# A change to a kernel

A Trainium2 kernel in raw Bass. Each change is traced through the code before it is run; then its result is given, and at the end why.

## The inputs

From the reference program:

~~~python
D_MODEL = 1024
BATCH = 1
SEQ = 512
DEPTH = 1
N_META = 16
BLOCK = 128
PAD = BLOCK - N_META
WINDOW = 128
A_HEADS = 8
A_KV_HEADS = 2
A_HEAD_DIM = 64
B_HEADS = 8
B_HEAD_DIM = 64
B_Q_RANK = 256
B_KV_RANK = 128
IDX_HEADS = 4
IDX_DIM = 64
TOPK_MAX = 256
N_BUCKETS = 32
MAX_DISTANCE = 128
TOTAL_HEADS = A_HEADS + B_HEADS
D_FF = -(-8 * D_MODEL // (3 * 256)) * 256
EPS = 1e-6
NEG = -1e30
IN_WIDTHS = (A_HEADS * A_HEAD_DIM, A_KV_HEADS * A_HEAD_DIM, A_KV_HEADS * A_HEAD_DIM,
             B_Q_RANK, B_KV_RANK, IDX_HEADS * IDX_DIM, IDX_DIM, IDX_HEADS, 2 * D_MODEL)
IN_SPLITS = tuple(sum(IN_WIDTHS[:i + 1]) for i in range(len(IN_WIDTHS) - 1))
D_IN = sum(IN_WIDTHS)
HEAD_DIM = 64
A_HEADS_2 = D_MODEL // 256
A_V_DIM = 2 * HEAD_DIM
A_WIDTH = A_HEADS_2 * A_V_DIM
B_HEADS_2 = D_MODEL // 128
B_KV_HEADS = max(1, B_HEADS_2 // 4)
B_GROUP = B_HEADS_2 // B_KV_HEADS
B_WIDTH = B_HEADS_2 * HEAD_DIM
D_FF_2 = -(-8 * D_MODEL // (3 * 256)) * 256
VA_W = A_WIDTH
def setup_inputs(seed=0):
    out = dict(first_inputs(seed))
    for name, value in second_inputs(seed + 1).items():
        if name != "x":
            out[name + "_2"] = value
    return out
def setup_inputs(seed=0):
    import zlib
    import numpy as np
    out = dict(_drawn_inputs(seed))
    spreads = {}
    factors = {'b_gates': 8.0,
     'q_norm_g': 8.0,
     'kv_norm_g': 4.826,
     'idx_k_ln_g': 3.27,
     'idx_k_ln_b': 5.704,
     'sinks': 8.0,
     'norm_mix_2': 3.536,
     'lambda_q1_2': 8.0,
     'lambda_k1_2': 3.091,
     'subln_gain_2': 6.679,
     'sink_logits_2': 64.0,
     'norm_ffn_2': 4.061,
     'norm_final_2': 8.052,
     'lambda_q2_2': 8.0,
     'lambda_k2_2': 8.0}
    for name, (base, spread) in spreads.items():
        noise = np.random.default_rng([zlib.crc32(name.encode()), seed]).standard_normal(out[name].shape)
        drawn = base * np.exp(spread * noise) if base else spread * noise
        out[name] = jnp.asarray(drawn.astype(out[name].dtype))
    for name, factor in factors.items():
        out[name] = (out[name] * factor).astype(out[name].dtype)
    return out
~~~

## The kernel

This version passes the check below. Parts that the changes do not touch are left out, as marked.

~~~python
from contextlib import ExitStack
import numpy as np
import concourse.bass as bass
from concourse import mybir
F32 = mybir.dt.float32
F32R = mybir.dt.float32r
BF16 = mybir.dt.bfloat16
I32 = mybir.dt.int32
ACT = mybir.ActivationFunctionType
ALU = mybir.AluOpType
AX_X = mybir.AxisListType.X
P = 128
D = 1024
KD = D // P
SEQ = 512
# ... lines 16 to 21 left out
FPARTS = (8, 6, 8)
assert sum(FPARTS) * P == FF
NFH = max(FPARTS)
HD = 64
NH = 8
EPS = 1e-6
NEG = -1e30
TAKEN = -3e38
MASK = 1e30
TOPK = 128
BUCKETS = 32
QSCALE = HD ** -0.5
LAMBDA0 = 0.8 - 0.6
RSQRT_SEED = float(0x5F3759DF)
TOKEN_SUMS = (0, 1, 3, 2)
NEAR = 2 * P
LEN_A = NEAR + P - 1
LEN_B = NKEY + P - 1
WIN2 = 3 * P
DIST = 7 * P
HN_ROW = 576
GATES1_COL = 1476
def bucket(dist):
    exact = BUCKETS // 2
    d = np.maximum(dist, 1).astype(np.float32)
    span = np.float32(np.log(128 / exact))
    large = exact + (np.log(d / np.float32(exact)) / span * np.float32(BUCKETS - exact)).astype(np.int32)
    return np.where(dist < exact, dist, np.minimum(large, BUCKETS - 1))
def bucket_rows():
    out = []
    for length, far in ((LEN_A, P), (LEN_B, 1 << 20)):
        dist = (length - P) - np.arange(length)
        dead = (dist < 0) | (dist >= far)
        hot = np.zeros((BUCKETS + 1, length), np.float32)
        live = np.flatnonzero(~dead)
        hot[bucket(dist[live]), live] = 1.0
        hot[BUCKETS, dead] = 1.0
        out.append(hot)
# ... lines 60 to 66 stand in the diff
    return (l - 1) * sum(counts) + sum(counts[:part])
def gate_pairs(l, part):
    first = gate_pairs_before(l, part)
    return [(p, first + (p - GATE_PLAIN[part]) // 2) for p in range(GATE_PLAIN[part], FPARTS[part], 2)]
def pair_list(l, part):
    return [e for i, n in gate_pairs(l, part) for e in ((i, 2 * n, False), (i + 1, 2 * n + 1, True))]
def before_part(l, part):
    return (l - 1) * sum(FPARTS) + sum(FPARTS[:part])
FPAIRS = FF // P // 2
def first_pair(part):
    return sum(FPARTS[:part]) // 2
def tile_col(part, i):
    return (first_pair(part) + i // 2 + FPAIRS * (i % 2)) * P
def hid_slot(part, i):
    return i // 2 + FPARTS[part] // 2 * (i % 2)
def summed_pairs(part):
    return first_pair(part) + GATE_PLAIN[part] // 2, first_pair(part) + FPARTS[part] // 2
def down_before(l, part):
    return KD * (3 * l - 3 + part)
SUM_DMAS = 16
SUMS_AT = {1: (0, 2, 3, 4, 5, 6, 8, 12, 14), 2: (0, 4, 8, 12, 12, 14, 16, 20, 24)}
PHASES = [("kv1", 4, KD, 1), ("bq1", 2, KD, 1), ("iq1", 2, KD, 1), ("aq1", 4, KD, 2), ("uq1", 4, 2, 1),
          ("gates1", 2 * KD, KD, 1), ("br1", 2 * KD, 4, 1), ("out1", KD, KD, 1),
          *feed_forward(1),
          ("kv2", 10, KD, 1), ("qa2", 4, KD, 1), ("qb2", 4, KD, 2),
          ("gates2", 2 * KD, KD, 1), ("br2", 2 * KD, 4, 1), ("out2", KD, KD, 1),
          *feed_forward(2)]
KC = {n: kc for n, _, kc, _ in PHASES}
PAIRS = {n: s // 2 for n, s, _, _ in PHASES}
LOADS = {n: d for n, _, _, d in PHASES}
PAIR0, LOAD0, AFTER = {}, {}, {}
_pairs = _loads = 0
for _i, (_n, _s, _kc, _d) in enumerate(PHASES):
    PAIR0[_n], LOAD0[_n] = _pairs, _loads
    AFTER[_n] = PHASES[_i + 1][0] if _i + 1 < len(PHASES) else None
    _pairs += _s // 2
    _loads += _s // 2 * _d
POOL_LOW = ("iq1", "aq1", "uq1", "gates1", "qa2", "qb2", "gates2")
# ... lines 105 to 148 left out
def window2_units():
    for i in range(NB):
        lo, hi = max(i - 1, 0), min(i + 1, NB - 1)
        n = hi - lo + 1
        w, m, bias = (0, n * P, META + P) if i == 0 else (0, n * P, META) if i == 2 else (META, 0, 0)
        for h in PAIRED:
            yield i, h, lo, n * P, w, m, bias, [(lo + c, w + P * c) for c in range(n)]
# ... lines 156 to 183 left out
def build(nc, t, out):
    with ExitStack() as ctx:
# ... lines 186 to 326 left out
        ft, o = at("ft", [P, 5, SEQ], o)
# ... lines 328 to 375 left out
        lo = [sem(f"lo{b}") for b in range(2)]
        mm = [sem(f"mm{b}") for b in range(2)]
# ... lines 378 to 392 left out
        lg_mm, lg_taken, lg_used = [sem(n) for n in "lg_mm lg_taken lg_used".split()]
        sel_ok, top_ok = sem("sel_ok"), sem("top_ok")
        th_ok = [sem(f"th_ok{b}") for b in range(2)]
        ph = {}
        for n, unused in (("w1", "meta"), ("la", "es"), ("df", ""), ("w2", "")):
            ph[n] = {k: sem(f"{n}_{k}") for k in "s neg p pt ptx pv meta es on".split() if k != unused}
        oT_mm, o_hi, o_lo = [sem(n) for n in "oT_mm o_hi o_lo".split()]
        mix_ok, mix_hi, mix_lo, t_ok, hid_ok, hid_hi, hid_lo = [
            sem(n) for n in "mix_ok mix_hi mix_lo t_ok hid_ok hid_hi hid_lo".split()]
        h_sq, h_sq2, hg_hi, hg_lo = [sem(n) for n in "h_sq h_sq2 hg_hi hg_lo".split()]
        biasD_ok, biasW_ok, dist_ok, df_sum, y_sq = [
            sem(n) for n in "biasD_ok biasW_ok dist_ok df_sum y_sq".split()]
        recip_ok, kbm_ok = sem("recip_ok"), sem("kbm_ok")
        gate_rest_in, rest_hi = sem("gate_rest_in"), sem("rest_hi")
        hg_ok, xt_sum, xt_hi, xt_lo = [sem(n) for n in "hg_ok xt_sum xt_hi xt_lo".split()]
        sums_in, ws_hi, ws_lo = [sem(n) for n in "sums_in ws_hi ws_lo".split()]
        ws_in = [sem(f"ws_in{half}") for half in range(2)]
        acc_x, acc_y, out_x, out_y, out_z, gate_ok = [sem(n) for n in "acc_x acc_y out_x out_y out_z gate_ok".split()]
        upper_ok = sem("upper_ok")
        fin_gain, fin_rms, fin_out = sem("fin_gain"), sem("fin_rms"), sem("fin_out")
        last_mm, last_add, last_sq, last_sum_ok = sem("last_mm"), sem("last_add"), sem("last_sq"), sem("last_sum_ok")
        fin_t, fin_ok = [sem("fin_t0"), sem("fin_t1")], [sem("fin_ok0"), sem("fin_ok1")]
        block = ctx.enter_context(nc.Block())
        def by_rows(w, k0=0, kc=None):
            v = w.rearrange("(k p) n -> p k n", p=P)
            return v if kc is None else v[:, k0:k0 + kc, :]
        win1, win2 = by_rows(t["w_in"][0]), by_rows(t["w_in_2"][0])
        @block.sync
        def _(sp):
            def load(name, i, b, src, col, piece=0, width=P):
                kc = KC[name]
                slot = stage[:, b, 0:kc * P].rearrange("p (k n) -> p k n", k=kc)
                if piece == 0 and not (name == "kv1" and isinstance(i, int) and i == 0):
                    sp.wait_ge(lo[b], PAIR0[name] + i)
                sp.dma_start(slot[:, :, piece:piece + width], src[:, :, bass.ds(col, width)]).then_inc(w_in[b], 16)
# ... lines 428 to 433 stand in the diff
                sp.wait_ge(lo[1], PAIR0[name] + i)
                sp.dma_start(stage[:, 1, SEQ:2 * SEQ].rearrange("p (k n) -> p k n", n=P),
                             w[:, KD // 2:, (FPAIRS + pair) * P:(FPAIRS + pair + 1) * P]).then_inc(w_in[1], 16)
                if q:
                    sp.wait_ge(ws_lo, 2 * q)
                sp.dma_start(wsum[:, 2 * SEQ:].rearrange("p (k n) -> p k n", n=P), by_rows(w_sums[l, m, 1])[:, :, pair * P:(pair + 1) * P]).then_inc(ws_in[1], 16)
            def load_down(name, i, b, wd, part):
                n = FPARTS[part] // 2
                sp.wait_ge(lo[b], PAIR0[name] + i)
                for half in range(2):
                    rows_ = by_rows(wd, first_pair(part) + FPAIRS * half, n)
                    sp.dma_start(stage[:, b, half * n * P:(half + 1) * n * P].rearrange("p (k n) -> p k n", k=n),
                                 rows_[:, :, bass.ds(i * (2 * P) + b * P, P)]).then_inc(w_in[b], 16)
            kv_cols = (1024, 1408, 512, 640)
            XQ = D // 4
            for q in range(4):
                sp.dma_start(xin[:, :, q * XQ:(q + 1) * XQ], t["x"][0].rearrange("(n p) d -> p n d", p=P)[:, :, q * XQ:(q + 1) * XQ]).then_inc(x_in[q], 16)
                if q == 1:
                    load("kv1", 0, 0, win1, kv_cols[0])
            for name, n in ROWS[1:]:
                src = t[name].rearrange("a (k p) -> (a k) p", p=P) if len(t[name].shape) == 2 else t[name].rearrange("(k p) -> k p", p=P)
                sp.dma_start(rows[ROW[name]:ROW[name] + n, :], src).then_inc(rows_in, 16)
            load("kv1", 0, 1, win1, kv_cols[1])
            sp.dma_start(tab[0:BUCKETS, :], t["rel_bias"]).then_inc(tab_in, 16)
            sp.dma_start(hotA[:], t["hot_a"]).then_inc(tab_in, 16)
            sp.dma_start(hotB[:], t["hot_b"]).then_inc(tab_in, 16)
            for n in range(2, 4):
                load("kv1", 1, n % 2, win1, kv_cols[n])
            sp.dma_start(wuk[:], t["w_uk"][0].rearrange("c h d -> c (h d)")).then_inc(wuk_in, 16)
            sp.dma_start(wuv[:], t["w_uv"][0].rearrange("c h d -> c (h d)")).then_inc(wuk_in, 16)
            for n in range(2):
                load("bq1", 0, n, win1, 768 + n * P)
            for n in range(2):
                load("iq1", 0, n, win1, 1152 + n * P)
            for n in range(4):
                for half in range(2):
                    load("aq1", n // 2, n % 2, win1, (n + 4 * half) * HD, half * HD, HD)
            for n in range(4):
                load("uq1", n // 2, n % 2, by_rows(t["w_uq"][0]), n * P)
                if n == 1:
                    sp.dma_start(stage[:, 0, 2 * P:KD * P].rearrange("p (k n) -> p k n", n=P), win1[:, 2:KD, GATES1_COL:GATES1_COL + P]).then_inc(gate_rest_in, 16)
            def layer_rest(l, win, gates_at, wa, wb, wo, wg, wu, wd):
                if l == 1:
                    sp.wait_ge(lo[0], PAIR0["gates1"])
                    sp.dma_start(stage[:, 0, 0:2 * P].rearrange("p (k n) -> p k n", n=P), win[:, 0:2, gates_at:gates_at + P]).then_inc(w_in[0], 16)
                    load("gates1", 0, 1, win, gates_at + P)
                with sp.Fori(2 - l, PAIRS[f"gates{l}"]) as i:
                    for b in range(2):
                        load(f"gates{l}", i, b, win, i * (2 * P) + (gates_at + b * P))
                with sp.Fori(0, PAIRS[f"br{l}"]) as i:
                    load(f"br{l}", i, 0, by_rows(wa), i * P)
                    load(f"br{l}", i, 1, by_rows(wb), i * P)
                with sp.Fori(0, PAIRS[f"out{l}"]) as i:
                    for b in range(2):
                        load(f"out{l}", i, b, by_rows(wo), i * (2 * P) + b * P)
                for part, ab in enumerate("abc"):
                    f0 = sum(FPARTS[:part])
                    for i in range(GATE_PLAIN[part]):
# ... lines 492 to 499 stand in the diff
                        for b in range(2):
                            load_down(f"dn{l}{ab}", i, b, wd, part)
            layer_rest(1, win1, GATES1_COL, t["w_branch_a"][0], t["w_branch_b"][0], t["w_out"][0],
                       t["w_ffn_gate"][0], t["w_ffn_up"][0], t["w_ffn_down"][0])
            with sp.Fori(0, PAIRS["kv2"] - 1) as i:
                for b in range(2):
                    load("kv2", i, b, win2, i * (2 * P) + (512 + b * P))
            for b in range(2):
                load("kv2", PAIRS["kv2"] - 1, b, win2, 2048 + b * P)
            with sp.Fori(0, PAIRS["qa2"]) as i:
                for b in range(2):
                    load("qa2", i, b, win2, i * (2 * P) + b * P)
            for n in range(4):
                for half in range(2):
                    load("qb2", n // 2, n % 2, win2, 1536 + (n + 4 * half) * HD, half * HD, HD)
            layer_rest(2, win2, 2304, t["w_branch_a_2"][0], t["w_branch_b_2"][0], t["w_out_2"][0],
                       t["w_ff_gate_2"][0], t["w_ff_up_2"][0], t["w_ff_down_2"][0])
            for n in range(NB):
                by_vector, by_scalar = ((1, 1), (1, 3), (2, 4), (3, 5))[n]
                halves = ((by_vector, by_scalar),) if n % 2 == 0 else ((1, 2), (1, 3)) if n == 1 else ((3, 4), (3, 5))
                for half, (by_vector, by_scalar) in enumerate(halves):
                    sp.wait_ge(fin_ok[0], by_vector)
                    sp.wait_ge(fin_ok[1], by_scalar)
                    cols = slice(half * SEQ, D if len(halves) == 1 else (half + 1) * SEQ)
                    sp.dma_start(out[0, n * P:(n + 1) * P, cols], yout[:, n, cols]).then_inc(fin_out, 16)
            sp.wait_ge(fin_out, (NB + 2) * 16)
        @block.gpsimd
        def _(pool):
            own = Tally(pool, pool_own)
            own.link(pool.memset(ident[:], 0.0))
            own.link(pool.affine_select(out=ident[:], in_=ident[:], compare_op=ALU.not_equal, fill=1.0, base=0,
                                        pattern=[[-1, P]], channel_multiplier=1))
            own.link(pool.memset(mask, MASK))
            own.link(pool.memset(mine8[:], 1.0))
# ... lines 534 to 557 left out
            def low(name, i, b):
                pool.wait_ge(hi[b], PAIR0[name] + i + 1)
                n = KC[name] * P
                pool.tensor_tensor(wl[:, b, 0:n], stage[:, b, 0:n], wh[:, b, 0:n].bitcast(F32), ALU.subtract).then_inc(lo[b], 1)
            def low_pair(name, i):
                low(name, i, 0)
                low(name, i, 1)
            def sum_dmas(l, part, first, last):
# ... lines 566 to 568 left out
                second = slice((FPAIRS + t0) * P, (FPAIRS + t1) * P)
                upper, lower = slice(0, D // 2), slice(D // 2, D)
                for n in range(first, last):
# ... lines 572 to 575 left out
                    to, src = ((s12[upper, cols], w[upper, second]), (s43[lower, cols], w[upper, cols]),
                               (s12[lower, cols], w[lower, second]), (s43[upper, cols], w[lower, cols]),
                               (s12[upper, cols], w[lower, second]), (s43[lower, cols], w[upper, second]),
# ... lines 579 to 600 left out
            for i in range(PAIRS["gates1"]):
# ... lines 602 to 606 left out
                if i == 0:
                    low("gates1", i, 1)
# ... lines 609 to 617 left out
            def feed_sums(l):
                pool.wait_ge(xt_sum, 4 * l - 3)
# ... lines 620 to 622 left out
            for b in range(2):
                pool.wait_ge(mm[b], PAIR0["br1"])
# ... lines 625 to 661 left out
            low("qb2", 0, 0)
            bias_unit(0)
            low("qb2", 0, 1)
            bias_unit(1)
            low("qb2", 1, 0)
            bias_unit(2)
            low("qb2", 1, 1)
# ... lines 669 to 679 left out
            for u in range(2, 16):
# ... lines 681 to 683 left out
                elif u < 4:
# ... lines 685 to 693 left out
        def _(act):
# ... lines 695 to 698 left out
            def high(name, i, b):
                act.wait_ge(w_in[b], 16 * (LOAD0[name] + LOADS[name]) + i * (16 * LOADS[name]))
                if not (name == "kv1" and isinstance(i, int) and i == 0):
                    act.wait_ge(mm[b], PAIR0[name] + i)
                n = KC[name] * P
                act.activation(wh[:, b, 0:n], stage[:, b, 0:n], ACT.Copy).then_inc(hi[b], 1)
            def high_next(name, i, last):
                if not last:
                    high(name, i + 1, 0)
                elif AFTER[name]:
                    high(AFTER[name], 0, 0)
            def only_high(name):
# ... lines 711 to 713 left out
                elif PAIRS[name] > 2:
# ... lines 715 to 791 left out
            act.wait_ge(mm[0], PAIR0["uq1"])
            act.activation(wh[:, 0, 2 * P:KD * P], stage[:, 0, 2 * P:KD * P], ACT.Copy).then_inc(rest_hi, 1)
            act.wait_ge(w_in[0], 16 * (LOAD0["gates1"] + 1))
            act.wait_ge(mm[0], PAIR0["gates1"])
# ... lines 796 to 872 left out
            def branches(l):
                name, m0 = f"br{l}", (l - 1) * KD
                def pair(i, last):
# ... lines 876 to 878 left out
                    else:
                        act.wait_ge(w_in[0], 16 * (LOAD0[f"out{l}"] + 1))
                        act.activation(wh[:, 0, SEQ:2 * SEQ], stage[:, 0, SEQ:2 * SEQ], ACT.Copy).then_inc(rest_hi, 1)
                        act.wait_ge(mm[0], PAIR0[f"out{l}"])
# ... lines 883 to 896 left out
                    act.activation(hg[:, bass.ds(2 * i + b, 1), :], hT[:, bass.ds(2 * i + b, 1), :], ACT.Copy,
                                   scale=gvec[:, bass.ds(2 * i + (grow + b), 1)]).then_inc(hg_ok, 1)
                def pair(i, last):
                    high(name, i, 1)
                    chunk(i, 0)
                    high_next(name, i, last)
                    chunk(i, 1)
                with act.Fori(0, PAIRS[name] - 1) as i:
                    pair(i, False)
                pair(PAIRS[name] - 1, True)
            def sum_high(q, half):
                act.wait_ge(ws_in[half], 16 * (q + 1))
                if q:
                    act.wait_ge(acc_x, 3 * (q - 1) + 2 + half)
                cols = slice(half * KD * P, (half + 1) * KD * P)
                act.activation(wsh[:, cols], wsum[:, cols], ACT.Copy).then_inc(ws_hi, 1)
            def second_high(name, i):
                act.wait_ge(w_in[1], 16 * (LOAD0[name] + LOADS[name]) + i * (16 * LOADS[name]))
                act.wait_ge(mm[1], PAIR0[name] + i)
                act.activation(wh[:, 1, SEQ:2 * SEQ], stage[:, 1, SEQ:2 * SEQ], ACT.Copy).then_inc(hi[1], 1)
            def token_sum_high(l, n):
                act.wait_ge(xt_sum, 4 * (l - 1) + n + 1)
                act.activation(xt[:, 0, TOKEN_SUMS[n]], (ta, tb)[n % 2][:], ACT.Copy).then_inc(xt_hi, 1)
            def inner_high(i, part, f0, inner=ft[:, 4, :]):
                act.wait_ge(hid_ok, f0 + i + 1)
                act.activation(hid[:, 0, hid_slot(part, i), :], inner, ACT.Copy).then_inc(hid_hi, 1)
            def swiglu(l, part):
                name, f0, entries = f"gu{l}{'abc'[part]}", before_part(l, part), pair_list(l, part)
                plain = GATE_PLAIN[part]
                if plain:
                    high(name, 0, 1)
                    high_next(name, 0, False)
                for i in range(plain):
                    if i:
# ... lines 931 to 948 stand in the diff
                def second_tile(i, q, up):
                    if up:
                        inner_high(i, part, f0, inner2[:])
                    else:
                        act.wait_ge(gate_ok, q + 2)
                        act.activation(tanh2[:], ft[:, 2, :], ACT.Tanh, scale=-0.5).then_inc(t_ok, 1)
                for e, (i, q, up) in enumerate(entries):
                    last = e == len(entries) - 1
                    x, _, y, z = pair_banks(up)
                    sum_high(q, 1)
                    act.wait_ge(acc_x, 3 * q + 1)
                    if e:
                        act.wait_ge(ev[0], PAIR0[name] + i)
                    act.activation(part_x[:, 0:HT], x, ACT.Copy).then_inc(out_x, 1)
                    if e:
                        second_tile(*entries[e - 1])
                    act.wait_ge(acc_y, 2 * q + 1)
                    if e:
                        act.wait_ge(ev[1], PAIR0[name] + i)
                    act.activation(part_z[:, HT:], y, ACT.Copy).then_inc(out_y, 1)
                    high_next(name, i, last)
                    act.wait_ge(acc_x, 3 * q + 2)
                    if e:
                        act.wait_ge(upper_ok, q + down_before(l, part))
                    act.activation(part_x[:, HT:], x, ACT.Copy).then_inc(out_x, 1)
                    if not last:
                        sum_high(q + 1, 0)
                    act.wait_ge(mm[1], PAIR0[name] + i + 1)
                    act.activation(part_z[:, 0:HT], z, ACT.Copy).then_inc(out_z, 1)
                    if not last:
                        second_high(name, i + 1)
                    elif part == 2:
                        high(f"dn{l}c", 0, 1)
                    if up:
                        inner_high(i - 1, part, f0)
                    else:
                        act.wait_ge(gate_ok, q + 1)
                        act.activation(ft[:, 1, :], ft[:, 0, :], ACT.Tanh, scale=0.5).then_inc(t_ok, 1)
# ... lines 987 to 1009 left out
            act.wait_ge(mm[1], PAIR0[name])
# ... lines 1011 to 1101 left out
        def _(v):
# ... lines 1103 to 1105 left out
            def low(name, i, b, by_pool=POOL_LOW):
                if name in by_pool:
                    return
                v.wait_ge(hi[b], PAIR0[name] + i + 1)
                n = KC[name] * P
                v.tensor_tensor(wl[:, b, 0:n], stage[:, b, 0:n], wh[:, b, 0:n].bitcast(F32), ALU.subtract).then_inc(lo[b], 1)
            def low_next(name, i, last):
                if not last:
                    low(name, i + 1, 0)
                elif AFTER[name]:
                    low(AFTER[name], 0, 0)
            def done(name, i, b):
                v.wait_ge(mm[b], PAIR0[name] + i + 1)
            def pairs(name, pair, first=0):
                if PAIRS[name] - 1 > first:
                    with v.Fori(first, PAIRS[name] - 1) as i:
# ... lines 1122 to 1154 left out
            def x_low(k):
# ... lines 1156 to 1159 left out
                elif k < 4:
# ... lines 1161 to 1179 left out
            low("kv1", 0, 0)
# ... lines 1181 to 1189 left out
            low("kv1", 0, 1)
# ... lines 1191 to 1209 left out
            low("kv1", 1, 0)
# ... lines 1211 to 1239 left out
            for i in range(2):
                if i:
                    low("kv1", i, 1)
# ... lines 1243 to 1248 left out
            low("bq1", 0, 1)
            take_scaled("bq1", 0, 0, bqT[:, 0, :], R)
            low("iq1", 0, 0, ())
            take_scaled("bq1", 0, 1, bqT[:, 1, :], R)
            low("iq1", 0, 1, ())
# ... lines 1254 to 1273 left out
            low("aq1", 0, 0, ())
# ... lines 1275 to 1280 left out
            low("aq1", 0, 1, ())
# ... lines 1282 to 1292 left out
            low("aq1", 1, 0, ())
# ... lines 1294 to 1299 left out
            low("aq1", 1, 1, ())
# ... lines 1301 to 1338 left out
            v.tensor_tensor(wl[:, 0, 0:2 * P], stage[:, 0, 0:2 * P], wh[:, 0, 0:2 * P].bitcast(F32), ALU.subtract).then_inc(lo[0], 1)
# ... lines 1340 to 1424 left out
            for t in range(len(units) // 2 + 4):
# ... lines 1426 to 1435 left out
                elif t == 1:
# ... lines 1437 to 1447 left out
            low("br1", 0, 0)
            heads_low(1, oB)
            def branches(l):
                name, m0 = f"br{l}", (l - 1) * KD
                def pair(i, last):
# ... lines 1453 to 1458 left out
                    if last:
                        v.wait_ge(hi[0], PAIR0[f"out{l}"] + 1)
                        v.tensor_tensor(wl[:, 0, 0:SEQ], stage[:, 0, 0:SEQ], wh[:, 0, 0:SEQ].bitcast(F32), ALU.subtract).then_inc(lo[0], 1)
# ... lines 1462 to 1469 left out
                    if not last:
                        low(name, i + 1, 1)
# ... lines 1472 to 1474 left out
                low(name, 0, 1)
# ... lines 1476 to 1486 left out
            def out_project(l, norm, hg0, grow):
# ... lines 1488 to 1495 left out
                def pair(i, last):
                    low(name, i, 1)
# ... lines 1498 to 1506 left out
            def token_sum(l, n):
# ... lines 1508 to 1512 left out
                elif n == 1:
                    ins = v.scalar_tensor_tensor(out=tb[:], in0=ta[:], scalar=-1.0, in1=hg[:, upper, HT:], op0=ALU.mult, op1=ALU.subtract)
                elif n == 2:
# ... lines 1516 to 1518 left out
                ins.then_inc(xt_sum, 1)
                v.wait_ge(xt_sum, 4 * (l - 1) + n + 1)
            def token_sum_low(l, n):
                v.wait_ge(xt_hi, 4 * (l - 1) + n + 1)
                m = TOKEN_SUMS[n]
                v.tensor_tensor(xt[:, 1, m], (ta, tb)[n % 2][:], xt[:, 0, m].bitcast(F32), ALU.subtract).then_inc(xt_lo, 1)
                v.wait_ge(xt_lo, 4 * (l - 1) + n + 1)
            def sum_low(q, half):
                v.wait_ge(ws_hi, 2 * q + half + 1)
                cols = slice(half * KD * P, (half + 1) * KD * P)
                v.tensor_tensor(wsl[:, cols], wsum[:, cols], wsh[:, cols].bitcast(F32), ALU.subtract).then_inc(ws_lo, 1)
            def second_low(name, i):
                v.wait_ge(hi[1], PAIR0[name] + i + 1)
                v.tensor_tensor(wl[:, 1, SEQ:2 * SEQ], stage[:, 1, SEQ:2 * SEQ], wh[:, 1, SEQ:2 * SEQ].bitcast(F32), ALU.subtract).then_inc(lo[1], 1)
            def opened(i, f0, gated, tanh):
                v.wait_ge(t_ok, f0 + i + 1)
                dv.link(v.scalar_tensor_tensor(out=gated, in0=tanh, scalar=1.0, in1=gated, op0=ALU.add, op1=ALU.mult))
            def times_up(name, i, f0, gated, between=None):
                if between:
                    between()
                done(name, i, 1)
                v.scalar_tensor_tensor(out=ft[:, 4, :], in0=gated, scalar=0.5, in1=psL[:, 1, :], op0=ALU.mult, op1=ALU.mult).then_inc(hid_ok, 1)
                v.memset(st[:, 11, 0:1], 0.0).then_inc(ev[1], 1)
            def inner_low(i, part, f0, inner=ft[:, 4, :]):
                v.wait_ge(hid_hi, f0 + i + 1)
                v.tensor_tensor(hid[:, 1, hid_slot(part, i), :], inner, hid[:, 0, hid_slot(part, i), :].bitcast(F32), ALU.subtract).then_inc(hid_lo, 1)
            def swiglu(l, part, head=None):
                name, f0, entries = f"gu{l}{'abc'[part]}", before_part(l, part), pair_list(l, part)
                first, q0, _ = entries[0]
                for i in range(first):
                    if i == 0:
                        low(name, i, 1)
                        new_rms(head[0])
                        diagonals_split(diag_r, rs[:, 0:4]).then_inc(diag_ok, 1)
                        token_sum(l, 0)
                        v.wait_ge(bcast, head[1])
                        v.tensor_copy(R, psT[:, 1, :]).then_inc(R_ok, 1)
                        low_next(name, i, False)
# ... lines 1557 to 1566 stand in the diff
                        low_next(name, i, False)
                    opened(i, f0, ft[:, 0, :], ft[:, 1, :])
# ... lines 1569 to 1582 stand in the diff
                    x = pair_banks(up)[0]
                    sum_ = ft[:, 3 if up else 2, :]
                    if up:
                        v.wait_ge(hid_ok, f0 + i)
                    v.wait_ge(acc_x, 3 * q + 3)
                    v.wait_ge(out_y, q + 1)
                    v.wait_ge(out_z, q + 1)
                    v.tensor_tensor(sum_.rearrange("p (a t) -> p a t", a=2), x.unsqueeze(1).broadcast_to([P, 2, HT]),
                                    part_z[:].rearrange("p (a t) -> p a t", a=2), ALU.add).then_inc(ev[1], 1)
                    v.wait_ge(ev[1], PAIR0[name] + i + 1)
                    if up:
                        product_of(1, inner2[:])
                    else:
                        v.tensor_tensor(sum_, sum_, R, ALU.mult).then_inc(gate_ok, 1)
                        v.wait_ge(gate_ok, q + 2)
                def last_steps(i, q, up):
                    if up:
                        inner_low(i - 1, part, f0)
                        inner_low(i, part, f0, inner2[:])
                    else:
                        for m in range(2):
                            v.wait_ge(t_ok, f0 + i + m + 1)
                            v.scalar_tensor_tensor(out=ft[:, 2 * m, :], in0=(ft[:, 1, :], tanh2[:])[m], scalar=1.0, in1=ft[:, 2 * m, :],
                                                   op0=ALU.add, op1=ALU.mult)
                for e, (i, q, up) in enumerate(entries):
                    last = e == len(entries) - 1
                    _, x1, y, _ = pair_banks(up)
                    sum_ = ft[:, 3 if up else 0, :]
                    if e:
                        second_tile(*entries[e - 1])
                    sum_low(q, 1)
                    if e:
                        last_steps(*entries[e - 1])
                    done(name, i, 0)
                    v.wait_ge(out_x, 2 * q + 1)
                    v.tensor_tensor(sum_[:, 0:HT], x1, part_x[:, 0:HT], ALU.add).then_inc(ev[0], 1)
# ... lines 1619 to 1622 left out
                    elif part == 2:
                        low(f"dn{l}c", 0, 1)
                    v.wait_ge(acc_y, 2 * q + 2)
# ... lines 1626 to 1628 left out
                    if up:
                        product_of(0, ft[:, 4, :])
# ... lines 1631 to 1634 left out
            def add_down(l, part, i, b):
# ... lines 1636 to 1638 left out
                v.tensor_tensor(ft[:, 2 * b, :], psL[:, b, :], R, ALU.mult).then_inc(upper_ok, 1)
                v.wait_ge(upper_ok, 2 * i + (2 * gate_pairs_before(l, part + 1) + down_before(l, part) + b + 1))
                v.tensor_tensor(hT[:, n, :], hT[:, n, :], ft[:, 2 * b, :], ALU.add).then_inc(ev[b], 1)
            def down(l, part):
                name, nxt = f"dn{l}{'abc'[part]}", f"gu{l}{'abc'[part + 1]}"
                first, q0, _ = pair_list(l, part + 1)[0]
                def pair(i, last):
                    low(name, i, 1)
                    add_down(l, part, i, 0)
                    low_next(name, i, last)
                    if last:
                        sum_low(q0, 0)
                        second_low(nxt, first)
# ... lines 1652 to 1664 left out
            def end_pair(i, last):
# ... lines 1666 to 1669 left out
                if not last:
                    low("dn1c", i + 1, 1)
# ... lines 1672 to 1676 left out
            low("kv2", 0, 1)
# ... lines 1678 to 1693 left out
            for i in range(PAIRS["kv2"]):
                if i:
                    low("kv2", i, 1)
# ... lines 1697 to 1713 left out
            low("qa2", 0, 1)
# ... lines 1715 to 1726 left out
            for name, dst in (("qa2", qaT), ("qb2", qbT)):
                for i in range(2):
                    if i or name == "qb2":
                        low(name, i, 1)
# ... lines 1731 to 1804 left out
            low("br2", 0, 0)
# ... lines 1806 to 1814 left out
            def last_part(i):
                if i:
                    low("dn2c", i, 1)
# ... lines 1818 to 1821 left out
                if i == PAIRS["dn2c"] - 2:
                    low("dn2c", i + 1, 1)
                add_squares(3, 2 * i + 1, sqacc[:, 0, :], sq[:])
            def add_last(half, b):
                v.wait_ge(last_mm, 2 * half + b + 1)
                x = hT[:, KD - 2 + b, half * HT:(half + 1) * HT]
                scaled = ft[:, 2 * b, half * HT:(half + 1) * HT]
# ... lines 1829 to 1855 left out
        def _(pe):
            def product(name, i, b, x, meta=0, made=None, between={}, order=None):
                pe.wait_ge(lo[b], PAIR0[name] + i + 1)
# ... lines 1859 to 1874 left out
                            ins = pe.matmul(dst, w[:, b, k * P:(k + 1) * P], x[:, part, k, c0:c1], start=done_ + n == 0, stop=done_ == kc - 1 and n == 2)
                ins.then_inc(mm[b], 1)
            def products(name, x, first=0, meta=0, made=None, order=None):
                if made:
                    product(name, first, 0, x, made=made, order=order)
                    product(name, first, 1, x)
                    first += 1
                if PAIRS[name] - first > 2:
                    with pe.Fori(first, PAIRS[name]) as i:
                        for b in range(2):
                            product(name, i, b, x, meta=meta)
                else:
                    for i in range(first, PAIRS[name]):
                        for b in range(2):
                            product(name, i, b, x, meta=meta)
            def half_product(dst, weights, c0, x, add=False):
                whi, wlo = weights
                for k in range(KD // 2):
                    cols = slice(c0 + k * P, c0 + (k + 1) * P)
                    for n, (w, part) in enumerate(((whi, 0), (whi, 1), (wlo, 0))):
                        ins = pe.matmul(dst, w[:, cols], x(part, k), start=not add and k + n == 0, stop=k == KD // 2 - 1 and n == 2, skip_group_check=True)
                return ins
            def tile_pair(l, part, e, i, q, up):
                name = f"gu{l}{'abc'[part]}"
                first, second, mixed = (wh[:, 0], wl[:, 0]), (wh[:, 1], wl[:, 1]), (wsh[:], wsl[:])
                x, x1, y, z = pair_banks(up)
                def rows_of(k0, t0):
                    return lambda part, k: hn[:, part, k0 + k, META + t0:META + t0 + HT]
                def token_sums(m):
                    return lambda part, k: xt[:, part, m, k, :]
                pe.wait_ge(lo[0], PAIR0[name] + i + 1)
                for b in range(2):
                    pe.wait_ge(ev[b], PAIR0[name] + i - 1)
                if e >= 2:
# ... lines 1909 to 1922 stand in the diff
                pe.wait_ge(out_x, 2 * q + 2)
                half_product(x, mixed, 3 * SEQ, token_sums(2), add=True).then_inc(acc_x, 1)
            def sums(which, col):
                for n in range(NB):
                    ins = pe.matmul(psT[:, 1, col + n:col + n + 1], which[:, n * P:(n + 1) * P], ones[:, 0:1], start=True, stop=True)
                return ins
            def spread_split(bank, d):
                for part in range(2):
                    ins = pe.matmul(psT[:, bank, :], ones_r[:], d[:, part].rearrange("p n c -> p (n c)"), start=part == 0, stop=part == 1)
                return ins
            def spread_rms(bank, d):
                return pe.matmul(psT[:, bank, :], ones[:], d.rearrange("p n c -> p (n c)"), start=True, stop=True)
            def at_work(count):
                for _ in range(count):
                    pe.transpose(psS[:, 0, 0:P], ident[:], ident[:])
            pe.wait_ge(pool_own, 2)
            at_work(6)
            pe.wait_ge(consts, 1)
            pe.wait_ge(g1_in, 16)
            pe.transpose(psT[:, 1, 0:KD], rows[0:KD, :], ident[0:KD, 0:KD]).then_inc(gvec_t, 1)
            at_work(4)
            def meta_columns():
                pe.wait_ge(meta_in, 32)
                for l in range(2):
                    for k in range(KD):
                        c = l * P + k * META
                        ins = pe.transpose(psT[:, 0, c:c + META], metain[:, l, k * P:(k + 1) * P], ident[0:META, 0:META])
                ins.then_inc(meta_t, 1)
            def other_gains():
                pe.wait_ge(rows_in, 16 * (len(ROWS) - 1))
                pe.wait_ge(gvec_ok, 1)
                pe.transpose(psT[:, 1, 0:NROWS], rows[:], ident[0:NROWS, 0:NROWS]).then_inc(gvec_t, 1)
            def x_columns(k0, k1):
                for k in range(k0, k1):
# ... lines 1957 to 1960 left out
                    elif k >= 6:
# ... lines 1962 to 1977 left out
            pe.wait_ge(lo[0], PAIR0["kv1"] + 1)
# ... lines 1979 to 1988 left out
            ins.then_inc(mm[0], 1)
# ... lines 1990 to 2002 left out
            products("kv1", hn, first=1, meta=1)
# ... lines 2004 to 2028 left out
            def logits(t):
                def unit():
                    if t == 0:
                        pe.wait_ge(key_taken, 2)
                    elif t >= 2:
# ... lines 2034 to 2054 left out
            def gate_quarters(l, j, part):
# ... lines 2056 to 2058 left out
                for quarter in mine:
                    i, b = divmod(quarter // 4, 2)
                    k0 = quarter % 4 * (KD // 4)
                    if k0 == 0:
                        pe.wait_ge(lo[b], PAIR0[name] + i + 1)
# ... lines 2064 to 2067 left out
                    if k0 + KD // 4 == KD:
                        ins.then_inc(mm[b], 1)
# ... lines 2070 to 2113 left out
            def head_keys(c):
# ... lines 2115 to 2117 left out
                elif c == 1:
# ... lines 2119 to 2126 left out
            def head_values(c):
# ... lines 2128 to 2130 left out
                elif c == 0:
                    pe.wait_ge(kz_even, 3)
                    pe.wait_ge(kz_odd, 3)
                elif c == 2:
# ... lines 2135 to 2188 left out
            for t in range(len(units) // 2 + 3):
# ... lines 2190 to 2194 left out
                elif t == 1:
# ... lines 2196 to 2207 left out
            def layer_rest(l, ssq0, norm):
# ... lines 2209 to 2227 left out
                for i in range(1, GATE_PLAIN[0]):
# ... lines 2229 to 2249 left out
            products("kv2", hn, first=1, meta=1)
# ... lines 2251 to 2266 left out
            products("qa2", hn, first=1)
# ... lines 2268 to 2311 left out
            for j in range(len(units) + 4):
                if j == 0:
                    pe.wait_ge(kbm_ok, 1)
                elif j < len(units) and j % 2 == 0:
                    pe.wait_ge(p["neg"], j)
                for u in (j, j + 1) if j < len(units) and j % 2 == 0 else ():
# ... lines 2318 to 2322 left out
                    elif i == NB - 1:
                        keys = kbm[r, NEAR:NKEY]
                    elif wcol == META:
# ... lines 2326 to 2376 left out
            first = PAIRS[name] - 1
            product(name, 0, 0, hid, made=(hid_lo, before_part(2, 2)), order=[hid_slot(2, i) for i in range(FPARTS[2])])
            product(name, 0, 1, hid)
            for i in range(1, first):
                for b in range(2):
                    product(name, i, b, hid)
            for half in range(2):
                for b in range(2):
                    if half == 0:
                        pe.wait_ge(lo[b], PAIR0[name] + first + 1)
                        pe.wait_ge(ev[b], PAIR0[name] + first)
# ... lines 2388 to 2428 left out
~~~

## The check

Each version is built for the chip and then run in the instruction-level simulator with its race detector on. The run must end, and the outputs must be finite and agree with the reference within bounds. A version can fail by a data race, a semaphore race, a deadlock, NaN or inf, wrong values, a read of memory that it has not written, or a refusal by the build. The simulator fills memory that was never written with NaN and refuses most reads of bytes that still belong to an earlier tile.

## Change 1, to the kernel above

~~~diff
--- before.py
+++ after.py
@@ -60,7 +60,7 @@
     return out
 def feed_forward(l):
     return [f for ab, n in zip("abc", FPARTS) for f in ((f"gu{l}{ab}", 2 * n, KD, 1), (f"dn{l}{ab}", KD, n, 2))]
-GATE_PLAIN = (4, 0, 0)
+GATE_PLAIN = (2, 0, 0)
 assert all((n - m) % 2 == 0 for n, m in zip(FPARTS, GATE_PLAIN))
 def gate_pairs_before(l, part):
     counts = [(n - m) // 2 for n, m in zip(FPARTS, GATE_PLAIN)]
@@ -428,6 +428,7 @@
             def load_pair(name, i, q, l, m, pair):
                 w = by_rows(w_ffn[l, m])
                 load(name, i, 0, w, pair * P)
+                sp.wait_ge(xt_sum, 4 * l)
                 if q:
                     sp.wait_ge(ws_lo, 2 * q - 1)
                 sp.dma_start(wsum[:, 0:2 * SEQ].rearrange("p (k n) -> p k n", n=P), by_rows(w_sums[l, m, 0])[:, :, pair * P:(pair + 1) * P]).then_inc(ws_in[0], 16)
@@ -492,8 +493,6 @@
                         load(f"gu{l}{ab}", i, 0, by_rows(wg), tile_col(part, i))
                         load(f"gu{l}{ab}", i, 1, by_rows(wu), tile_col(part, i))
                     sp.wait_ge(sums_in, 16 * SUM_DMAS * (3 * l - 3 + part + 1))
-                    if part == 0:
-                        sp.wait_ge(xt_sum, 4 * l)
                     for i, q, up in pair_list(l, part):
                         load_pair(f"gu{l}{ab}", i, q, l, "u" if up else "g", first_pair(part) + (i - up) // 2)
                     with sp.Fori(0, PAIRS[f"dn{l}{ab}"]) as i:
@@ -931,18 +930,16 @@
                         high_next(name, i, False)
                     act.wait_ge(ev[0], PAIR0[name] + i + 1)
                     act.activation(ft[:, 1, :], ft[:, 0, :], ACT.Tanh, scale=0.5).then_inc(t_ok, 1)
-                    if i < 2:
-                        token_sum_high(l, i)
-                    elif i == 2:
-                        token_sum_high(l, 3)
+                    token_sum_high(l, i)
                     if i < plain - 1:
                         high(name, i + 1, 1)
                     else:
+                        token_sum_high(l, 2)
+                        token_sum_high(l, 3)
+                    inner_high(i, part, f0)
+                    if i == plain - 1:
                         sum_high(entries[0][1], 0)
                         second_high(name, entries[0][0])
-                    if i == 1:
-                        token_sum_high(l, 2)
-                    inner_high(i, part, f0)
                 if not plain:
                     sum_high(entries[0][1], 0)
                     second_high(name, entries[0][0])
@@ -1557,10 +1554,6 @@
                         v.wait_ge(R_ok, head[1])
                     elif i == 1:
                         token_sum(l, 1)
-                    elif i == 2:
-                        token_sum_low(l, 1)
-                    elif i == 3:
-                        token_sum_low(l, 3)
                     done(name, i, 0)
                     v.tensor_tensor(ft[:, 0, :], psL[:, 0, :], R, ALU.mult).then_inc(ev[0], 1)
                     if i:
@@ -1569,14 +1562,15 @@
                     if i == 1:
                         token_sum_low(l, 0)
                         token_sum(l, 2)
-                    elif i == 2:
+                        token_sum_low(l, 1)
                         token_sum(l, 3)
+                    times_up(name, i, f0, ft[:, 0, :], (lambda: low(name, i + 1, 1)) if i < first - 1 else None)
+                    inner_low(i, part, f0)
+                    if i == first - 1:
                         token_sum_low(l, 2)
-                    elif i == first - 1:
+                        token_sum_low(l, 3)
                         sum_low(q0, 0)
                         second_low(name, first)
-                    times_up(name, i, f0, ft[:, 0, :], (lambda: low(name, i + 1, 1)) if i < first - 1 else None)
-                    inner_low(i, part, f0)
                 def product_of(m, inner):
                     v.scalar_tensor_tensor(out=inner, in0=ft[:, 2 * m, :], scalar=0.5, in1=ft[:, 3, :], op0=ALU.mult, op1=ALU.mult).then_inc(hid_ok, 1)
                 def second_tile(i, q, up):
@@ -1909,14 +1903,22 @@
                     pe.wait_ge(upper_ok, q - 1 + down_before(l, part))
                     pe.wait_ge(out_z, q - 1)
                 half_product(x, first, 0, rows_of(0, 0)).then_inc(acc_x, 1)
-                pe.wait_ge(ws_lo, 2 * q + 1)
-                pe.wait_ge(xt_lo, 4 * l)
-                half_product(y, mixed, 0, token_sums(0)).then_inc(acc_y, 1)
-                half_product(x1, first, SEQ, rows_of(KD // 2, 0)).then_inc(mm[0], 1)
+                if part == 0 and e == 0:
+                    half_product(x1, first, SEQ, rows_of(KD // 2, 0)).then_inc(mm[0], 1)
+                    pe.wait_ge(lo[1], PAIR0[name] + i + 1)
+                    pe.wait_ge(xt_lo, 4 * l)
+                    half_product(z, second, SEQ, token_sums(3)).then_inc(mm[1], 1)
+                    pe.wait_ge(ws_lo, 2 * q + 1)
+                    half_product(y, mixed, 0, token_sums(0)).then_inc(acc_y, 1)
+                else:
+                    pe.wait_ge(ws_lo, 2 * q + 1)
+                    half_product(y, mixed, 0, token_sums(0)).then_inc(acc_y, 1)
+                    half_product(x1, first, SEQ, rows_of(KD // 2, 0)).then_inc(mm[0], 1)
                 pe.wait_ge(out_x, 2 * q + 1)
                 half_product(x, mixed, SEQ, token_sums(1), add=True).then_inc(acc_x, 1)
-                pe.wait_ge(lo[1], PAIR0[name] + i + 1)
-                half_product(z, second, SEQ, token_sums(3)).then_inc(mm[1], 1)
+                if part or e:
+                    pe.wait_ge(lo[1], PAIR0[name] + i + 1)
+                    half_product(z, second, SEQ, token_sums(3)).then_inc(mm[1], 1)
                 pe.wait_ge(ws_lo, 2 * q + 2)
                 pe.wait_ge(out_y, q + 1)
                 half_product(y, mixed, 2 * SEQ, rows_of(KD // 2, HT), add=True).then_inc(acc_y, 1)
~~~

### Trace

1. Inventory, in diff order.
- `GATE_PLAIN` becomes (2, 0, 0). Part 0 has 2 plain tiles and three pairs; q, `summed_pairs` and all counts built on them move.
- `load_pair` gains `sp.wait_ge(xt_sum, 4 * l)` between the stage 0 load and the first `wsum` DMA.
- `layer_rest` on sp loses that wait.
- Act `swiglu`: sums 0 and 1 rounded at tiles 0 and 1, then 2 and 3 at the last plain tile. `sum_high` and `second_high` follow `inner_high`.
- Vector `swiglu`: the i==2 and i==3 steps fold into i==1. `token_sum_low` 2 and 3, `sum_low` and `second_low` follow `inner_low`.
- PE `tile_pair`: for part 0, e 0 the order is x, x1, z, y. Elsewhere the order is the old one, without the `xt_lo` wait.

2. Counts. `gate_pairs(1,0)` is (2,0),(4,1),(6,2), so `pair_list` gives i=2..7 with q=0..5. Counts per part are 3,3,4, so part 1 starts at q=6, part 2 at q=12 and layer 2 at q=20. Both `gate_ok` targets of a pair, q+1 and q+2, use the even q of its entry: 0,2,4 give 1,2 then 3,4 then 5,6. `upper_ok` in `add_down` uses `2*gate_pairs_before(l, part+1)+down_before`, which for part 0 is 6, one per tile. `acc_x` takes 3 per q, `acc_y` 2. All follow the constant.

3. Summed columns. `summed_pairs(0)` is (1, 4). `load_pair` asks for pair (i-up)//2 = 1,1,2,2,3,3. The range covers each. Plain tiles 0 and 1 use pair 0 through `tile_col`. Does the DMA count change? `SUM_DMAS` is 16 whatever the width; the middle of `sum_dmas` is left out.

4. Tile 0 by hand (B = PAIR0). Act has done `high(name,0,1)` and `high(name,1,0)`. Vector does token sum 0 (`xt_sum` 1), R, then `low_next` (`lo[0]` B+2), ft0 (`ev[0]` B+1). Act does tanh, `token_sum_high(l,0)`, then `high(name,1,1)` on `mm[1]` B+1. Vector's `low(name,1,1)` inside `times_up` gets `hi[1]` B+2, since i=0 < first-1=1. `inner_high` and `inner_low` close the tile.

5. Tile 1. Vector does sum 1 (`xt_sum` 2), ft0, then `low_next(name,1)`, needing `hi[0]` B+3. That needs sp's stage 0 load of tile 2. Would the `xt_sum` wait make a cycle, since sums 2 and 3 come later on Vector? The load is issued before the new wait, with `lo[0]` B+2 already reached, so no cycle there. sp's earlier wait is `sums_in`; Pool's `feed_sums` needs `xt_sum` 4l-3, reached at tile 0. Its remaining lines are left out.

6. Tile 1 continued. Vector: `opened`; low 0 (`xt_hi` 1); sum 2 overwrites `ta`; low 1 (`xt_hi` 2); sum 3 overwrites `tb`. Act: high 1, high 2 on `xt_sum` 3, high 3 on `xt_sum` 4. Is `tb` overwritten before high 1 read it? `token_sum_low(l,1)` waits `xt_hi` 2 and precedes `token_sum(l,3)`. `ta` is likewise covered by low 0. The relative order 0,2,1,3,2,3 on Vector is that of the old code.

7. Act then waits `hid_ok` f0+2. Vector reaches `times_up` after sum 3 with `mm[1]` B+2, then `inner_low`, lows 2 and 3 with `xt_hi` 3 and 4, `sum_low(q0,0)`, `second_low` on `hi[1]` B+3. Act's `sum_high` needs `ws_in[0]`, which sp gives after `xt_sum` 4. `second_high` needs `mm[1]` B+2 and sp's stage 1 load, which needs `lo[1]` B+2 from step 4. No cycle.

8. Moved `wsum` wait. Each first-half DMA still follows `xt_sum` 4l, and the second half follows on sp. Later pairs find it met. Only the stage 0 load escapes it, guarded by `lo[0]`.

9. PE, first pair (i=2, q=0). x needs `lo[0]` B+3 and `ev` B+1. x1 needs no `wsum` data: it reads `wh`/`wl` slot 0 columns SEQ on, written whole by `high` and `low`. z reads slot 1 columns SEQ on, covered by `lo[1]` B+3, and xt part 3, covered by `xt_lo` 4l. y waits `ws_lo` 1. The next x add waits `out_x` 1: Act copies x on `acc_x` 1 after `sum_high(0,1)`, with no need of y or z. Acyclic.

10. PSUM bits. Would starting z before y's start or x's add clear x's flags? The Trainium skill's PSUM page says a start clears the whole bank on its quadrants. The old order started y, x1 and z while x had adds to come, and z while y had one, so x lies apart from the others and y apart from z. The new starts of z then y cannot clear x. x1 has no add.

11. PSUM reuse. z formerly followed `out_x`, hence Act's `inner_high` and Vector's read of `psL[:, 1]`. Does z now overtake that read? z needs `lo[1]` B+3, from `second_low`, now after `times_up` and the `hid_hi` wait of `inner_low`. Ordered. x1 lost the `ws_lo` wait; it follows `lo[0]` B+3, incremented by Vector after its read of `psL[:, 0]`. ScalarE, VectorE and GpSimdE queues are strict FIFO by the same page, and `times_up` already signals its read through a later memset. In the old code x1 could run before tile 3's `times_up`, so x1 is not `psL[:, 1]`.

12. Removed `xt_lo` wait in the else branch. PE has waited 4l in part 0, e 0 of the same layer, before every later entry. z's increment of `mm[1]` reaches B+3, releasing `second_high(name, 3)`; only z reads slot 1, so that overwrite is safe.

13. Scratch. Vector reads `ta` and `tb` in lows 2 and 3 after `times_up`, while Act may already write `wsh` by `sum_high(0,0)` and `part_x` on `acc_x` 1. Formerly `ev[0]` of tile 3 ordered low 3 before those. This matters only if those buffers overlay `ta`/`tb`; their layout is left out and no printed line shows an overlay.

14. Weighing. Counts, waits and the reordered PE groups close. The riskiest new access is the early z into its bank, closed by `second_low` standing after `times_up` and `inner_low`. The remaining doubt is the unprinted placement of `ta` and `tb`. Forecast: the version should pass; if it fails, a data race on that scratch is likeliest.

Verdict before the run: it passes the check (chance of passing: 70 in 100).

### Result

The version passed the check. It also gave the right result on a Trainium2 chip.

## Why change 1 passed

A near version deadlocked:

~~~text
DeadlockException: Deadlock detected!
simulate(): machine quiescent with 9 timeline(s) still parked — deadlock:
  Core 0: DVE waits for ACT, ACT waits for SP, SP waits for DVE.
  The program has branches, so an instruction said to be still to come may never run.
  Core 0: DVE is stuck at I-5433 (TensorTensor, kernel.py:1109): hi0 (Sem102) is 30 and must be >= 31. ACT I-2204 (Activation, kernel.py:704) would add 1, but comes 1 instruction after I-2203, where ACT is stuck; 75 more instructions would add to it.
[cut]
~~~

From that version to this one:

~~~diff
--- before.py
+++ after.py
@@ -429,4 +429,5 @@
                 w = by_rows(w_ffn[l, m])
                 load(name, i, 0, w, pair * P)
+                sp.wait_ge(xt_sum, 4 * l)
                 if q:
                     sp.wait_ge(ws_lo, 2 * q - 1)
@@ -493,6 +494,4 @@
                         load(f"gu{l}{ab}", i, 1, by_rows(wu), tile_col(part, i))
                     sp.wait_ge(sums_in, 16 * SUM_DMAS * (3 * l - 3 + part + 1))
-                    if part == 0:
-                        sp.wait_ge(xt_sum, 4 * l)
                     for i, q, up in pair_list(l, part):
                         load_pair(f"gu{l}{ab}", i, q, l, "u" if up else "g", first_pair(part) + (i - up) // 2)
~~~

The riskiest place is the last plain tile, now i=1. Vector runs `low_next(name, i, False)` before `token_sum(l, 2)` and `token_sum(l, 3)`. That call waits on `hi[0]` for tile 2, whose stage 0 load is the first act of `load_pair`. The new `sp.wait_ge(xt_sum, 4 * l)` stands after that load, so the load goes out, Scalar rounds it, and Vector goes on to the sums that release sp.

In the near version the wait stood before the `load_pair` loop and held that load back. PAIR0["gu1a"] is 2+1+1+2+2+8+8+4 = 28, so `low("gu1a", 2, 0)` needs `hi[0]` at 28+2+1 = 31. The message shows "hi0 (Sem102) is 30 and must be >= 31", and DVE, ACT and SP waiting in a ring. ACT's blocked wait is likely that on `w_in[0]`, and SP's likely that on `xt_sum`.

The kernel before the change was safe with the wait outside. Its sum 3 came at i == 2, while the first paired tile's load was first needed by the `low_next` of tile 3.

The rule comes from the code, and the message confirms it: a wait may not precede a load that the producer of its semaphore needs first.

The trace in hindsight. The forecast was right. Step 5 decided it: it asked whether the `xt_sum` wait closes a cycle at tile 1, and answered with the load issued ahead of it. Recounted: q starts 0, 6, 12 and 20; `summed_pairs(0)` is (1, 4); `hi[0]` B+3 is 31 in layer 1, the message's number.

Step 11 inferred x1's bank from the old order, and step 10 inferred separate banks the same way, since `pair_banks` is left out. Step 13 left the placement of `ta` and `tb` open, and steps 3 and 5 rested partly on unprinted Pool lines. The passing run settles these for the checker. The right result on the chip agrees, but does not by itself prove the absence of a race.

To carry over. When fewer loop trips pull a producer's steps closer to the next phase's prefetch, list what the producing engine waits for before its last increment, and check that no DMA it needs is queued behind a wait on that increment.
